# A change to a kernel

A Trainium2 kernel in raw Bass. Each change is traced through the code before it is run; then its result is given, and at the end why.

## The inputs

From the reference program:

~~~python
D_MODEL = 1024
BATCH = 1
SEQ = 512
DEPTH = 2
N_EVEN = (DEPTH + 1) // 2
N_ODD = DEPTH // 2
D_FF = 2816
MIX_WIDTH = D_MODEL
HALF = MIX_WIDTH // 2
CONV_WIDTH = 4
RG_WIDTH = HALF
RG_BLOCKS = 8
RG_BLK = RG_WIDTH // RG_BLOCKS
RG_C = 8.0
ML_HEADS = 4
ML_DH = HALF // ML_HEADS
ML_CHUNK = 64
ML_NORM_EPS = 1e-6
RK_WIDTH = HALF
RK_HEADS = 8
RK_DH = RK_WIDTH // RK_HEADS
RK_DECAY_LORA = 32
RK_A_LORA = 32
RK_G_LORA = 64
RK_NORM_EPS = 64e-5
GLA_HEADS = 4
GLA_DK = 64
GLA_DV = HALF // GLA_HEADS
GLA_GATE_LORA = 16
GLA_TAU = 16.0
GLA_CHUNK = 64
GLA_NORM_EPS = 1e-5
DEEPNORM_ALPHA = (2.0 * DEPTH) ** 0.25
DEEPNORM_BETA = (8.0 * DEPTH) ** -0.25
LN_EPS = 1e-5
EVEN_SIZES = (RG_WIDTH, RG_WIDTH, 2 * HALF, HALF, HALF, 2 * ML_HEADS)
EVEN_IN = sum(EVEN_SIZES)
RK_SIZES = (RK_WIDTH, RK_WIDTH, RK_WIDTH, RK_DECAY_LORA, RK_A_LORA, RK_G_LORA)
RK_IN = sum(RK_SIZES)
GLA_SIZES = (GLA_HEADS * GLA_DK, GLA_HEADS * GLA_DK, HALF, GLA_GATE_LORA, HALF)
GRID_W = 64
NA_KH = 8
def setup_inputs(seed=0):
    out = dict(first_inputs(seed))
    for name, value in second_inputs(seed + 1).items():
        if name != "x":
            out[name + "_2"] = value
    return out
def setup_inputs(seed=0):
    import zlib
    import numpy as np
    out = dict(_drawn_inputs(seed))
    spreads = {}
    factors = {'mem_norm_g_2': 2.716}
    for name, (base, spread) in spreads.items():
        noise = np.random.default_rng([zlib.crc32(name.encode()), seed]).standard_normal(out[name].shape)
        drawn = base * np.exp(spread * noise) if base else spread * noise
        out[name] = __import__('jax').numpy.asarray(drawn.astype(out[name].dtype))
    for name, factor in factors.items():
        out[name] = (out[name] * factor).astype(out[name].dtype)
    return out
~~~

## The kernel

This version passes the check below. Parts that the changes do not touch are left out, as marked.

~~~python
from contextlib import ExitStack, nullcontext
import numpy as np
import concourse.bass as bass
from concourse import mybir
from dataclasses import dataclass
F32 = mybir.dt.float32
F32R = mybir.dt.float32r
ALU = mybir.AluOpType
ACT = mybir.ActivationFunctionType
AX_X = mybir.AxisListType.X
P = 128
S = 512
# ... lines 13 to 16 left out
FT = DFF // P
FH = FT // 2
# ... lines 19 to 22 left out
PRIME = 4
# ... lines 24 to 35 left out
    def __init__(self, sem, base=PRIME):
        self.sem, self.base = sem, base
    def at(self, n):
        return self.base + n
# ... lines 40 to 62 left out
    at = 0
# ... lines 64 to 119 left out
    at, out = 0, {}
# ... lines 121 to 129 left out
        at = start[name]
# ... lines 131 to 163 left out
class Chain:
# ... lines 165 to 170 left out
    def wait(self, n=None):
        self.eng.wait_ge(self.sig.sem, self.sig.at(self.n if n is None else n))
# ... lines 173 to 192 left out
def program(nc, t):
# ... lines 194 to 197 left out
    with ctx:
        def sb(name, shape, dt=F32, scope=ctx):
            return scope.enter_context(nc.sbuf_tensor(name, shape, dt))
# ... lines 201 to 225 left out
        raw_loaded = [ctx.enter_context(nc.semaphore(f"raw_loaded{s}")) for s in range(2)]
# ... lines 227 to 231 left out
        hi_ready, lo_ready, chunk_used = signal("hi_ready"), signal("lo_ready"), signal("chunk_used")
# ... lines 233 to 243 left out
        rest_ready, z_ready = signal("rest_ready"), signal("z_ready")
# ... lines 245 to 269 left out
        block_hi, block_lo, block_used, block_sums = (signal(n) for n in ("block_hi", "block_lo", "block_used", "block_sums"))
# ... lines 271 to 281 left out
        def fetch(sp, n0, i, u, size):
            c, s = i * 2 + (n0 + u), (n0 + u) % 2
            sp.wait_ge(lo_ready.sem, c + (PRIME - 1))
            sp.dma_start(raw[:, s, 0:size], t["weights"][c, :, 0:size]).then_inc(raw_loaded[s], 16)
        def split_hi(act, n0, i, u, size):
            c, s = i * 2 + (n0 + u), (n0 + u) % 2
            act.wait_ge(raw_loaded[s], (half(n0, i, u) + 1) * 16)
            act.wait_ge(chunk_used.sem, c + (PRIME - 1))
            act.activation(w_hi[:, s, 0:size], raw[:, s, 0:size], ACT.Copy).then_inc(hi_ready.sem, 1)
        def split_lo(dve, n0, i, u, size):
            c, s = i * 2 + (n0 + u), (n0 + u) % 2
            dve.wait_ge(hi_ready.sem, c + (PRIME + 1))
            dve.tensor_tensor(w_lo[:, s, 0:size], raw[:, s, 0:size], w_hi[:, s, 0:size].bitcast(F32),
                              ALU.subtract).then_inc(lo_ready.sem, 1)
        def for_chunks(eng, n, body, unroll=2, peel=2):
# ... lines 297 to 305 left out
        def ahead(step, eng, n0, n, k):
            def body(i, u):
                if isinstance(i, int):
                    c = n0 + 2 * i + u + k
                    if c < n_chunks:
                        step(eng, c - c % 2, 0, c % 2, plan[c][1])
                else:
                    step(eng, n0 + k, i, u, plan[n0][1])
# ... lines 314 to 316 left out
        def linear(pe, out, s, at, kts, hi, lo, first=True, last=True, group=True):
# ... lines 318 to 341 left out
        with stage_block() as block:
            @block.sync
            def _(sp):
                for sig in (hi_ready, lo_ready, chunk_used):
                    sp.sem_inc(sig.sem, PRIME)
                sp.sem_inc(raw_loaded[0], 16)
# ... lines 348 to 374 left out
        def early_hi(act, nb, c, v):
            act.wait_ge(raw_loaded[c % 2], (c // 2 + 1) * 16)
            act.wait_ge(chunk_used.sem, PRIME + nb.gone)
            act.activation(nb.early[v][0], raw[:, c % 2, :], ACT.Copy).then_inc(hi_ready.sem, 1)
        def early_lo(dve, nb, c, v):
            dve.wait_ge(hi_ready.sem, PRIME + c + 1)
            dve.tensor_tensor(nb.early[v][1], raw[:, c % 2, :], nb.early[v][0].bitcast(F32),
                              ALU.subtract).then_inc(lo_ready.sem, 1)
        def third_hi(act, c):
            act.wait_ge(raw_loaded[c % 2], (c // 2 + 1) * 16)
# ... lines 385 to 388 left out
        def lead_vector(dve, n0):
            nb = norm[0]
            def centre(t, k):
                x = X[:, k, halves[t]]
                dve.tensor_tensor(x, x, bank[7 - t][:, 0:HS], ALU.subtract).then_inc(lead_shifted.sem, 1)
# ... lines 394 to 436 left out
        def lead_pool(pool):
            nb = norm[0]
            for q in range(2 * KT):
# ... lines 440 to 443 left out
                pool.tensor_tensor(x_lo[:, k, t], X[:, k, t], x_hi[:, k, t].bitcast(F32),
                                   ALU.subtract).then_inc(split_ready.sem, 1)
        def lead_tensor(pe, n0):
# ... lines 447 to 453 left out
            for k in range(KT):
                pe.wait_ge(split_ready.sem, split_ready.at(k + 1))
                for c in range(2):
                    if k == 0:
                        pe.wait_ge(lo_ready.sem, PRIME + n0 + c + 1)
# ... lines 459 to 477 left out
        def whole_lead_pool(pool):
            for k in range(KT):
                pool.wait_ge(rounded.sem, rounded.at(k + 1))
                pool.tensor_tensor(x_lo[:, k, :], X[:, k, :], x_hi[:, k, :].bitcast(F32),
                                   ALU.subtract).then_inc(split_ready.sem, 1)
        def whole_lead_vector(dve):
            for q in range(4):
# ... lines 485 to 488 left out
                dve.tensor_tensor(quarter(w_lo[:, 0, :], q), quarter(raw[:, 0, :], q), quarter(w_hi[:, 0, :], q).bitcast(F32),
                                  ALU.subtract).then_inc((conv_b if q < 3 else lo_ready).sem, 1)
        def whole_lead_tensor(pe, n0):
            for k in range(KT):
                if k % 2 == 0 and k < KT - 2:
                    pe.wait_ge(conv_b.sem, conv_b.at(k // 2 + 1))
                elif k == KT - 2:
                    pe.wait_ge(lo_ready.sem, PRIME + n0 + 1)
# ... lines 497 to 501 left out
        def lead_counts():
# ... lines 503 to 507 left out
            counts[f"half_psum{norm[0].p}"] += norm[0].used[0] is None
# ... lines 509 to 511 left out
        def shift_tensor(pe, acc, shift=SHIFT):
            if norm[0] is None:
# ... lines 514 to 516 left out
        def centre_vector(dve, n, scale, b, before=BEFORE, shift=SHIFT):
# ... lines 518 to 549 left out
        def half_tiles(pe, nb, tiles, hi, lo, first, c=None):
            part = lambda f, t: (lambda k: f(k)[:, halves[t]])
            for v, (s, at, ks) in enumerate(tiles):
                if c is not None:
                    pe.wait_ge(lo_ready.sem, PRIME + c + v + 1)
                linear(pe, bank[nb.banks[v]][:, 0:HS], s, at, ks, part(hi, 0), part(lo, 0), first=first, last=True,
                       group=False).then_inc(half_psum[nb.p].sem, 1)
            half_sums(pe, nb, 0)
            for v, (s, at, ks) in enumerate(tiles):
                pe.wait_ge(half_centred[nb.p].sem, half_centred[nb.p].at(v + 1))
                out, n = bank[nb.banks[v]][:, HS:S], 3
                mm = linear(pe, out, s, at, ks[:n], part(hi, 1), part(lo, 1), first=first, last=False, group=False)
                if v == 0:
                    half_stats(pe, nb, 0)
                mm = linear(pe, out, s, at + n * P, ks[n:], part(hi, 1), part(lo, 1), first=False, last=True, group=False)
                if nb.used[v] is None:
# ... lines 566 to 572 left out
        def half_residual(dve, nb, t, v):
# ... lines 574 to 577 left out
            elif nb.used[v] is None:
# ... lines 579 to 583 left out
        def half_variance(dve, nb, t):
            var = half_var[nb.p]
            dve.wait_ge(var.sem, var.at(2 * t + 1))
            dve.tensor_tensor(stats[:, 0, halves[t]], bank[7 - t][:, HS:S], stats[:, 1, halves[t]],
                              ALU.subtract).then_inc(var.sem, 1)
# ... lines 589 to 624 left out
        EARLY = dict(zsum_ready=SHIFT - 1, mean_ready=1, centred=KT - 2, square_ready=KT - 2, square_used=KT - 3,
                     part_ready=KT - 3, z_ready=KT - 2)
        LATE = dict(half_psum=2, half_shifted=2, half_centred=4, half_squared=4, half_part=4, half_means=2, half_var=4,
                    half_rstd=4)
        def swiglu(l, which):
# ... lines 630 to 633 left out
            with scope:
# ... lines 635 to 643 left out
                joined = norm[0] is not None
                lead_tiles = 2 * KT if joined else KT
                c6 = n1 + 2 * KT - 4
                nb = Boundary(l, which, 0.5 / ALPHA, (4, 5), (c6 + 2, c6 + 3), acc, accq, sq, 1 - norm[0].p if joined else 0,
                              tuple((wide(g_hi, k), wide(g_lo, k)) for k in (FH, FH + 4)), c6 + 2, True)
                h0, h1 = halves
                S0, LATE = 3, 10
# ... lines 651 to 653 left out
                def weight_block(w, j, q):
                    at = q % 4 * 512
                    return w[:, other if q < 4 or isinstance(j, int) and j == FT - 1 else own, at:at + 512]
                def raw_block(u, b):
                    return raw[:, (n0 + u) % 2, 512 * b:512 * b + 512]
                def sum_block(m):
                    return g_plain[:, 18 + m, :]
                def block_source(u, q):
                    return (raw_block(u, 2), sum_block(1), sum_block(2), sum_block(0), raw_block(u, 3), raw_block(u, 1),
                            sum_block(3))[q]
# ... lines 664 to 673 left out
                def used_of(j, q):
                    return block_used.at(-6 * S0 + q + 1) + j * 6
                def combined_of(j, n):
                    return combined.at(-5 * S0 + n) + j * 5
                with stage_block(True) as block:
                    @block.sync
                    def _(sp):
                        first = ahead(fetch, sp, n0, FT, 2)
                        second = ahead(fetch, sp, n1, 2 * KT, 2)
                        first(0, 0)
                        first(0, 1)
# ... lines 685 to 688 left out
                        with sp.Fori(1, FT // 2 - 1) as i:
                            for u in range(2):
                                first(i, u)
                        for u in range(2):
                            first(FT // 2 - 1, u)
# ... lines 694 to 697 left out
                        with sp.Fori(1, KT - 1) as i:
# ... lines 699 to 703 left out
                    def _(pe):
                        def gate_up(i, u):
                            s, j = (n0 + u) % 2, i * 2 + u
                            pe.wait_ge(lo_ready.sem, j + (PRIME + n0 + 1))
# ... lines 708 to 711 left out
                        def block_product(j, u, q):
                            if q == 6:
                                pe.wait_ge(lo_ready.sem, j + (PRIME + n0 + 1))
                            else:
                                pe.wait_ge(block_lo.sem, block_lo.at(-6 * S0 + q + 1) + j * 6)
# ... lines 717 to 730 left out
                                pe.matmul(out, wh[:, w], xl, start=False, stop=False, skip_group_check=True)
                                mm = pe.matmul(out, wl[:, w], xh, start=False, stop=k == 3, skip_group_check=True)
                            mm.then_inc((chunk_used if q == 6 else block_used).sem, 1)
                        def blocks_of(j, u):
                            for q in range(7):
                                if j is S0:
                                    if q in (1, 2):
                                        pe.wait_ge(t_low.sem, t_low.at(q))
                                    elif q in (3, 5):
                                        pe.wait_ge(t_rest.sem, t_rest.at(q // 2))
                                block_product(j, u, q)
                        def g_tile(g, first):
                            def tile(k):
                                if first and k >= FH - 1:
                                    pe.wait_ge(rest_ready.sem, rest_ready.at(k + 1))
                                return g[:, k, :]
                            return tile
                        def down(i, v, first=False):
                            for u in range(2):
                                s = (n1 + u) % 2
                                pe.wait_ge(lo_ready.sem, i * 4 + (PRIME + n1 + 2 * v + u + 1))
                                if u == 0:
                                    pe.wait_ge(z_ready.sem, z_ready.at(-1 + v) + i * 2)
                                linear(pe, bank[4 + v][:, :], s, 0, range(FH * u, FH * u + FH), g_tile(g_hi, first),
                                       g_tile(g_lo, False), first=u == 0, last=u == 1).then_inc(chunk_used.sem, 1)
                        if joined:
                            lead_tensor(pe, n0)
# ... lines 758 to 761 left out
                        blocks_of(S0, 1)
                        with pe.Fori(2, FT // 2 - 1) as i:
# ... lines 764 to 768 left out
                        down(0, 0, first=True)
                        down(0, 1)
                        with pe.Fori(1, BEFORE // 2) as i:
# ... lines 772 to 775 left out
                        for v in range(2):
                            pe.wait_ge(lo_ready.sem, PRIME + c6 + v + 1)
                            pe.wait_ge(z_ready.sem, z_ready.at(BEFORE - 1 + v))
                            linear(pe, bank[4 + v][:, :], (c6 + v) % 2, 0, range(FH, FT), g, h, last=False, group=False)\
                                .then_inc(chunk_used.sem, 1)
                        half_tiles(pe, nb, [((c6 + v) % 2, 0, range(0, FH)) for v in range(2)], g, h, False, c6 + 2)
                    @block.scalar
                    def _(act):
# ... lines 784 to 798 left out
                        def late_round(j):
# ... lines 800 to 802 left out
                            else:
                                act.wait_ge(lo_ready.sem, PRIME + n1)
# ... lines 805 to 808 left out
                        def block_high(j, u, q):
                            if q in (0, 4, 5):
                                act.wait_ge(raw_loaded[(n0 + u) % 2], half_loads(j, u))
                            else:
                                act.wait_ge(block_sums.sem, block_sums.at(-4 * S0 + (0, 2, 3, 1, 0, 0, 4)[q]) + j * 4)
                            if j is S0:
                                act.wait_ge(chunk_used.sem, PRIME + n0 + (2 if q < 4 else 3))
                            elif isinstance(j, int) and j == FT - 1 and q >= 4:
# ... lines 817 to 823 left out
                        def half_loads(j, u):
                            if isinstance(j, int):
# ... lines 826 to 833 left out
                        def body(j, u, v, early):
                            block_high(j + 1, v, 0)
                            copy_first(j, u)
                            if early:
                                round_g(j - 1, v)
                            for q in (1, 2, 3):
                                block_high(j + 1, v, q)
                            half_silu(j, u, 1)
                            block_high(j + 1, v, 4)
                            block_high(j + 1, v, 5)
                            half_silu(j, u, 0)
                            block_high(j + 1, v, 6)
# ... lines 846 to 856 left out
                        block_high(S0, 1, 0)
# ... lines 858 to 860 left out
                        block_high(S0, 1, 1)
                        t_high(3, 3)
                        block_high(S0, 1, 2)
                        block_high(S0, 1, 3)
                        t_high(4, 5)
                        silu_of(2, 0)
                        for q in (4, 5, 6):
                            block_high(S0, 1, q)
                        body(S0, 1, 0, True)
                        with act.Fori(2, LATE // 2) as i:
                            for u in range(2):
                                body(i * 2 + u, u, 1 - u, True)
                        body(LATE, 0, 1, True)
                        body(LATE + 1, 1, 0, False)
                        with act.Fori(LATE // 2 + 1, FT // 2 - 1) as i:
                            for u in range(2):
                                body(i * 2 + u, u, 1 - u, False)
# ... lines 878 to 900 left out
                        with act.Fori(1, BEFORE) as i:
# ... lines 902 to 913 left out
                    def _(dve):
# ... lines 915 to 921 left out
                        def block_low(j, u, q):
                            if q == 6:
                                dve.wait_ge(hi_ready.sem, j + (PRIME + n0 + 1))
                            else:
                                dve.wait_ge(block_hi.sem, block_hi.at(-6 * S0 + q + 1) + j * 6)
                            dve.tensor_tensor(weight_block(w_lo, j, q), block_source(u, q), weight_block(w_hi, j, q).bitcast(F32),
                                              ALU.subtract).then_inc((lo_ready if q == 6 else block_lo).sem, 1)
                        def combine(j, u, q, g):
                            if q == 1:
                                dve.wait_ge(block_used.sem, used_of(j, 1))
                                dve.wait_ge(first_copied.sem, first_copied.at(1 - S0) + j)
# ... lines 933 to 941 left out
                            elif q == 5:
                                dve.wait_ge(block_used.sem, used_of(j, 5))
                                dve.tensor_tensor(silu[:, u, h0], U2, region(u, 2), ALU.add).then_inc(combined.sem, 1)
                            elif q == 6:
                                dve.wait_ge(chunk_used.sem, j + (PRIME + n0 + 1))
                                if g is None:
                                    dve.wait_ge(rest_ready.sem, rest_ready.at(-1) + j)
                                out = prod[:, u, :] if g is None else g
                                dve.tensor_tensor(out[:, h1], U2, region(u, 3), ALU.add).then_inc(combined.sem, 1)
                                dve.wait_ge(act_ready.sem, act_ready.at(1) + j)
# ... lines 952 to 962 stand in the diff
                        if joined:
                            lead_vector(dve, n0)
                        else:
                            whole_lead_vector(dve)
                            split(0, 0)
                            rest(0, 0)
# ... lines 969 to 974 stand in the diff
                        rest(0, 1)
                        if joined:
                            dve.wait_ge(x_stored.sem, x_stored.at(32))
                        dve.tensor_tensor(T1R, T1R, X[:, 0:4, h0], ALU.subtract).then_inc(t_raw.sem, 1)
                        dve.wait_ge(t_raw.sem, t_raw.at(2))
                        dve.tensor_tensor(T2R, T2R, T1R, ALU.subtract).then_inc(t_raw.sem, 1)
                        dve.wait_ge(t_raw.sem, t_raw.at(3))
                        dve.tensor_tensor(T4R, T4R, T2R, ALU.subtract).then_inc(t_raw.sem, 1)
                        block_low(S0, 1, 0)
                        t_split(2, 1)
                        block_low(S0, 1, 1)
                        t_split(1, 2)
# ... lines 987 to 994 stand in the diff
                                body(i * 2 + u, u, 1 - u, True)
                        body(LATE, 0, 1, False)
                        body(LATE + 1, 1, 0, False)
                        with dve.Fori(LATE // 2 + 1, FT // 2 - 1) as i:
                            for u in range(2):
                                body(i * 2 + u, u, 1 - u, False)
                        j = FT - 2
                        for q in range(7):
                            combine(j, 0, q, g_plain[:, FT + j, :])
                            if q < 4:
# ... lines 1005 to 1027 left out
                        split2(BEFORE + 1, 0)
                        half_residual(dve, nb, 0, 0)
                        half_residual(dve, nb, 0, 1)
                        early_lo(dve, nb, n1 + 2 * KT, 0)
                    @block.gpsimd
                    def _(pool):
                        def low_g(j, u):
                            pool.wait_ge(rounded.sem, rounded.at(lead_tiles + 1) + j)
                            pool.tensor_tensor(g_lo[:, j, :], prod[:, u, :], g_hi[:, j, :].bitcast(F32),
                                               ALU.subtract).then_inc(rest_ready.sem, 1)
                        def late_low(j):
# ... lines 1039 to 1098 stand in the diff
                        half_part_sum(pool, nb, 0)
            counts = lead_counts()
            counts["rounded"] += FT
            n = FT - S0
            end_stage(act_ready=FT, product_ready=FT, rest_ready=FT, block_hi=6 * n, block_lo=6 * n, block_used=6 * n,
                      block_sums=4 * n, combined=5 * n, first_copied=n, t_raw=4, t_rounded=4, t_low=2, t_rest=2, **counts, **EARLY)
            if joined:
                x_stored.advance(32)
            x_back.advance(16)
            norm[0] = nb
        def part_of_output(pe, c0, i, kts, first):
            j, v = divmod(i, 2)
            c = c0 + j
            return linear(pe, bank[i][:, :], c % 2, (v * KT + kts[0]) * P, kts, *x_parts(), first=first, last=not first,
                          group=False)
        def mixer_out(l, begun, rest, ready):
# ... lines 1115 to 1118 left out
            with scope:
                nm = f"o{stage_no[0]}_"
                sq = sb(nm + "sq", [P, 2, S], F32, scope)
                sums = sb(nm + "sums", [P, 2, S], F32, scope)
# ... lines 1123 to 1126 left out
                early = tuple((early_his[:, v, :], early_los[:, v, :]) for v in range(2))
                acc, accq = sums[:, 0, :], sums[:, 1, :]
                hi, lo = x_parts()
                nb = Boundary(l, 1, 1.0 / ALPHA, (4, 5), (None, n0 + n - 1), acc, accq, sq, 1 - norm[0].p, early, n0, False)
                with stage_block(True) as block:
# ... lines 1132 to 1135 left out
                    def _(pe):
                        for j in range(n):
                            u = j % 2
                            s = (n0 + u) % 2
                            pe.wait_ge(lo_ready.sem, PRIME + n0 + j + 1)
# ... lines 1141 to 1217 left out
                def at(kb, *shape, rows=P):
                    n = int(np.prod(shape))
                    ap = arena[0:rows, kb * 256:kb * 256 + n]
                    return ap.rearrange("p (a b) -> p a b", b=shape[-1])
# ... lines 1222 to 1229 left out
        def even_project(n0, at, U, QK, O, VT, fr, rate, ucol):
# ... lines 1231 to 1241 left out
            with stage_block(True) as block:
# ... lines 1243 to 1248 left out
                def _(pe):
                    def chunk(j):
                        s, b = (n0 + j) % 2, first_bank(j)
                        pe.wait_ge(lo_ready.sem, PRIME + n0 + j + 1)
# ... lines 1253 to 1371 left out
                def _(dve):
# ... lines 1373 to 1401 left out
                    for j in range(n):
# ... lines 1403 to 1416 left out
                        elif j == RGG:
# ... lines 1418 to 1425 left out
                            dve.tensor_tensor(fr[:, 2, :], rows[:, 0, :], fr[:, 1, :], ALU.subtract).then_inc(frame_ready.sem, 1)
# ... lines 1427 to 1458 left out
        def mlstm(at, U, QK, O, VT, fr, ucol):
# ... lines 1460 to 1469 left out
            with stage_block() as block:
                @block.tensor
                def _(pe):
# ... lines 1473 to 1484 left out
                    def sums(h):
                        pe.wait_ge(h_ready.sem, h_ready.at(h))
                        for st in range(ST):
                            pe.wait_ge(masked.sem, masked.at(ST * h + st + 1))
                            pe.matmul(bank[4][:, span(st)], VT[:, st, h * P:(h + 1) * P], W[h % 2][:, st, span(st)],
                                      start=st == 0, stop=st == ST - 1)
                            mm = pe.matmul(bank[5][:, span(st)], const["ones"], W[h % 2][:, st, span(st)],
                                           start=st == 0, stop=st == ST - 1)
                        mm.then_inc(attended.sem, 1)
# ... lines 1494 to 1502 left out
                    for h in range(H4 + 1):
# ... lines 1504 to 1514 left out
                        if h == H4:
                            pe.wait_ge(lo_ready.sem, PRIME + c_next[0] + 2)
# ... lines 1517 to 1522 left out
                        if h == H4 - 1:
                            pe.wait_ge(lo_ready.sem, PRIME + c_next[0] + 1)
# ... lines 1525 to 1579 left out
                def _(dve):
# ... lines 1581 to 1607 left out
                    def centre(h):
                        hb = H[:, h % 2, :]
                        dve.wait_ge(mean_ready.sem, mean_ready.at(h + 1))
                        dve.tensor_tensor(hb, hb, bank[3][:, :], ALU.subtract).then_inc(centred.sem, 1)
# ... lines 1612 to 1636 left out
                def _(pool):
                    def low(h):
                        pool.wait_ge(rounded.sem, rounded.at(h + 1))
                        pool.tensor_tensor(x_lo[:, 4 + h, :], H[:, h % 2, :], x_hi[:, 4 + h, :].bitcast(F32),
                                           ALU.subtract).then_inc(rest_ready.sem, 1)
# ... lines 1642 to 1663 left out
                def at(kb, *shape, rows=P):
                    n = int(np.prod(shape))
                    ap = arena[0:rows, int(kb * 256):int(kb * 256) + n]
                    return ap if len(shape) == 1 else ap.rearrange("p (a b) -> p a b", b=shape[1])
# ... lines 1668 to 1675 left out
        def gla(n0, at, RK, one_less, OG, lora, scan_reset):
# ... lines 1677 to 1695 left out
            with stage_block(True) as block:
# ... lines 1697 to 1707 left out
                def _(pe):
                    def first_tile(j):
                        i, u, s = j // 2, j % 2, (n0 + j) % 2
                        pe.wait_ge(lo_ready.sem, PRIME + n0 + j + 1)
# ... lines 1712 to 1859 left out
                def _(dve):
# ... lines 1861 to 1868 left out
                    def shift(j):
                        dve.wait_ge(chunk_used.sem, PRIME + n0 + j + 1)
                        for v in range(2):
# ... lines 1872 to 1877 left out
                            last = dve.scalar_tensor_tensor(
# ... lines 1879 to 1989 left out
        def rwkv_features(n0, at, RK, one_less, KD, BI, BV, GO, last, masks, kappa, lora, reset):
# ... lines 1991 to 2000 left out
            with stage_block() as block:
                @block.sync
                def _(sp):
# ... lines 2004 to 2007 left out
                    sp.wait_ge(lo_ready.sem, PRIME + n0 + 2)
# ... lines 2009 to 2013 left out
                def _(pe):
# ... lines 2015 to 2029 left out
                    def gate_part(g):
                        c, v, q = g // 8, g // 4 % 2, g % 4
                        if g % 8 == 0:
                            pe.wait_ge(lo_ready.sem, PRIME + n0 + c + 1)
# ... lines 2034 to 2109 left out
                def _(dve):
                    ch = Chain(dve, dve_chain)
                    def early(k):
# ... lines 2113 to 2119 left out
                        dve.tensor_tensor(CP[:, k, :], CUM[:, k, :], LW[:, k, :], ALU.subtract).then_inc(frame_ready.sem, 1)
# ... lines 2121 to 2400 left out
        def rwkv_chunks(at, RK, KD, BI, BV, BD, last, strict, incl, half_centre, lora):
# ... lines 2402 to 2424 left out
            with stage_block() as block:
                @block.tensor
                def _(pe):
# ... lines 2428 to 2546 left out
                    pe.wait_ge(lo_ready.sem, PRIME + c_out + 1)
# ... lines 2548 to 2555 left out
                    pe.wait_ge(lo_ready.sem, PRIME + c_out + 2)
# ... lines 2557 to 2617 left out
                def _(pool):
# ... lines 2619 to 2629 left out
                    def low(b):
                        pool.wait_ge(rounded.sem, rounded.at(b + 1))
                        pool.tensor_tensor(x_lo[:, 0:4, tokens(b)], KD[:, :, tokens(b)], x_hi[:, 0:4, tokens(b)].bitcast(F32),
                                           ALU.subtract).then_inc(split_ready.sem, 1)
# ... lines 2634 to 2715 left out
        def next_vector(dve, work, gain, l, acc, n0):
            ln, nb = post[0] is None, post[0] or norm[0]
            def centre(t, k):
                x = X[:, k, halves[t]]
                dve.tensor_tensor(x, x, bank[7 - t][:, 0:HS], ALU.subtract).then_inc(lead_shifted.sem, 1)
# ... lines 2721 to 2733 left out
            def low(t, k):
                h = halves[t]
                dve.wait_ge(rounded.sem, rounded.at(t * KT + k + 1))
                dve.scalar_tensor_tensor(out=x_lo[:, k, h], in0=X[:, k, h], scalar=of_next(gain, l, k),
                                         in1=x_hi[:, k, h].bitcast(F32), op0=ALU.mult,
                                         op1=ALU.subtract).then_inc(split_ready.sem, 1)
            first, second = (centre, scale) if ln else (gained, residual)
# ... lines 2741 to 2776 left out
        def next_scalar(act, work, gain, l, acc, n0):
# ... lines 2778 to 2791 left out
            for t in range(2):
# ... lines 2793 to 2821 left out
                if gain and t == (0 if split_first(nb) else 1):
                    act.wait_ge(raw_loaded[n0 % 2], (n0 // 2 + 2) * 16)
                    act.wait_ge(chunk_used.sem, PRIME + n0 + (1 if nb.early[0] is None else -1))
                    act.activation(w_hi[:, n0 % 2, :], raw[:, n0 % 2, :], ACT.Copy).then_inc(hi_ready.sem, 1)
        def next_tensor(pe, acc, n0, mean_last):
# ... lines 2827 to 2835 left out
            for k in range(KT):
                pe.wait_ge(split_ready.sem, split_ready.at(k + 1))
                for c in range(2):
                    if k == 0:
                        pe.wait_ge(lo_ready.sem, PRIME + n0 + c + 1)
# ... lines 2841 to 2861 left out
        def next_counts(more=True):
# ... lines 2863 to 2889 left out
        def post_tiles(pe, nb, tiles, hi, lo, first, c=None, used=0):
            part = lambda f, t: (lambda k: f(k)[:, halves[t]])
            n = 4
            for v, (s, at, ks) in enumerate(tiles):
                if c is not None:
                    pe.wait_ge(lo_ready.sem, PRIME + c + v + 1)
# ... lines 2896 to 2960 left out
        def project_qkv(l, n0, n, Q, KM, VM, work, factor):
# ... lines 2962 to 2965 left out
            with stage_block(True) as block:
# ... lines 2967 to 2980 left out
                def _(pe):
                    def chunk(i, u, b, apart=False):
                        s = (n0 + u) % 2
                        pe.wait_ge(lo_ready.sem, i * 2 + (PRIME + n0 + u + 1))
# ... lines 2985 to 3027 left out
        def attend(l, Q, KM, VM, o_hi, o_lo, work, factor):
# ... lines 3029 to 3058 left out
            with ExitStack() as scope:
# ... lines 3060 to 3093 left out
                with stage_block() as block:
# ... lines 3095 to 3108 left out
                    def _(pe):
                        def gate_steps(lo_, hi_):
                            for q in range(lo_, hi_):
                                k, kt = q // KT, q % KT
                                c = g0 + k // 2
                                if kt == 0:
                                    if k % 2 == 0:
                                        pe.wait_ge(lo_ready.sem, PRIME + c + 1)
                                    if k >= 2:
                                        pe.wait_ge(gates_ready.sem, gates_ready.at(k - 1))
                                mm = linear(pe, bank[6 + k % 2][:, :], c % 2, (k % 2 * KT + kt) * P, [kt], hi, lo,
                                            first=kt == 0, last=kt == KT - 1)
# ... lines 3121 to 3170 left out
                        def values(p):
# ... lines 3172 to 3175 left out
                            for j in range(n):
                                for r in range(2):
                                    if kind == "d":
                                        v = VB[:, 0, j, half[r]] if j < 4 else VB[:, j - 3, y, half[r]]
                                        out, first, last = slice(0, P), j == 0, j == n - 1
                                    else:
                                        at = 64 * (2 * hp + r)
                                        v = VA[:, 4 * y + j, at:at + 64] if kind == "a" else VM[:, j % 2, at:at + 64]
                                        out, first, last = slice(j // 2 * P, j // 2 * P + P), j % 2 == 0, j % 2 == 1
# ... lines 3185 to 3187 left out
                        def branches(n):
                            j, v = divmod(n, 2)
                            c = b0 + j
                            if v == 0:
                                pe.wait_ge(lo_ready.sem, PRIME + c + 1)
# ... lines 3193 to 3224 left out
                        for j in range(NP):
                            c = n1 + j
                            u = j % 2
                            pe.wait_ge(lo_ready.sem, PRIME + c + 1)
                            if j == 0:
                                for ks in (range(KT - 2), range(KT - 2, KT)):
                                    for i in range(2):
                                        pe.wait_ge(lo_ready.sem, PRIME + c + i + 1)
                                        if i:
                                            pe.wait_ge(state_ready.sem, state_ready.at(KT - 1))
                                        for k in ks:
                                            pe.wait_ge(split_ready.sem, split_ready.at(k + 1))
                                            for v in range(2):
                                                mm = linear(pe, bank[OUT_BANKS[2 * i + v]][:, :], (c + i) % 2, (v * KT + k) * P, [k], hi, lo,
                                                            first=k == 0, last=k == KT - 1)
# ... lines 3240 to 3334 left out
                    def _(dve):
# ... lines 3336 to 3372 left out
                        def leave_out(p):
                            dve.wait_ge(o_rounded.sem, o_rounded.at(p + 1))
                            dve.tensor_tensor(into(o_lo, p), value_bank(p), into(o_hi, p).bitcast(F32),
                                              ALU.subtract).then_inc(o_ready.sem, 1)
# ... lines 3377 to 3458 left out
                    def _(pool):
# ... lines 3460 to 3477 left out
                        for n in range(KT):
                            pool.wait_ge(rounded.sem, rounded.at(n + 1))
                            pool.tensor_tensor(x_lo[:, n, :], mg[:, n % 2, :], x_hi[:, n, :].bitcast(F32),
                                               ALU.subtract).then_inc(split_ready.sem, 1)
# ... lines 3482 to 3492 left out
        def conv_ffn(l, work):
# ... lines 3494 to 3496 left out
            with ExitStack() as scope:
# ... lines 3498 to 3504 left out
                more = n1 + 2 * KT < n_chunks
                early = tuple((wide(g_hi, a), wide(g_lo, b)) for a, b in ((FH, FH), (FH + 6, FH + 4)))
# ... lines 3507 to 3510 left out
                with stage_block(True) as block:
# ... lines 3512 to 3516 left out
                    def _(pe):
# ... lines 3518 to 3523 left out
                        def up(i, u, b, apart=False):
                            s, j = (n0 + u) % 2, i * 2 + u
                            pe.wait_ge(lo_ready.sem, j + (PRIME + n0 + 1))
# ... lines 3527 to 3537 left out
                        for n in range(SPLIT):
                            for u in range(2):
                                c = n1 + 2 * n + u
                                pe.wait_ge(lo_ready.sem, PRIME + c + 1)
                                if n >= 2 and u == 0:
                                    pe.wait_ge(z_ready.sem, z_ready.at(n - 1))
                                if n == 0:
                                    pe.wait_ge(rest_ready.sem, rest_ready.at(FH if u == 0 else FT - 1))
# ... lines 3546 to 3549 left out
                        for v in range(2):
                            pe.wait_ge(lo_ready.sem, PRIME + c6 + v + 1)
# ... lines 3552 to 3556 left out
                    def _(act):
# ... lines 3558 to 3575 left out
                        def body(i, u, b):
                            split(i, u)
                            taps(i, u, b)
                            round_(i + u - 1, 1 - u)
# ... lines 3580 to 3612 left out
                    def _(dve):
# ... lines 3614 to 3643 left out
                        def body(i, u, at):
                            split(i, u)
                            factors(i, u, at)
                            product(i + u - 1, 1 - u)
                            outer(i, u, at)
# ... lines 3649 to 3669 left out
                    def _(pool):
                        def body(i, u):
                            j = i * 2 + u
                            pool.wait_ge(rounded.sem, rounded.at(2 * KT + 1) + j)
                            pool.tensor_tensor(g_lo[:, j, :], prod[:, u, :], g_hi[:, j, :].bitcast(F32),
                                               ALU.subtract).then_inc(rest_ready.sem, 1)
# ... lines 3676 to 3720 left out
        at = 64 * (b % 2)
# ... lines 3722 to 3724 left out
def lay_out_rpb(rpb):
    tile, first = np.arange(4), np.array([0, 8, 24, 32])
# ... lines 3727 to 3732 left out
        at = np.broadcast_to(kr - r + 7, seen.shape), np.where(seen, key - col + 15, 0)
# ... lines 3734 to 3772 left out
~~~

## The check

Each version is built for the chip and then run in the instruction-level simulator with its race detector on. The run must end, and the outputs must be finite and agree with the reference within bounds. A version can fail by a data race, a semaphore race, a deadlock, NaN or inf, wrong values, a read of memory that it has not written, or a refusal by the build. The simulator fills memory that was never written with NaN and refuses most reads of bytes that still belong to an earlier tile.

## Change 1, to the kernel above

~~~diff
--- before.py
+++ after.py
@@ -952,11 +952,37 @@
                                 dve.tensor_tensor(out[:, h0], silu[:, u, h0], region(u, 0), ALU.mult)
                                 dve.wait_ge(combined.sem, combined_of(j, 5))
                                 dve.tensor_tensor(out[:, h1], silu[:, u, h1], out[:, h1], ALU.mult).then_inc(product_ready.sem, 1)
-                        def body(j, u, v, early):
+                        def sums(j, u, ms):
+                            a, s1, s2, s3, s4 = raw_block(u, 2), *(sum_block(m) for m in range(4))
+                            for m in ms:
+                                if m == 0:
+                                    if isinstance(j, int):
+                                        dve.wait_ge(raw_loaded[(n0 + u) % 2], ((n0 + j) // 2 + 1) * 16)
+                                    else:
+                                        dve.wait_ge(raw_loaded[(n0 + u) % 2], (j - u) * 8 + ((n0 + u) // 2 + 1) * 16)
+                                    if j is S0:
+                                        dve.wait_ge(chunk_used.sem, PRIME + n0 + 2)
+                                    else:
+                                        dve.wait_ge(block_lo.sem, block_lo.at(-6 * S0 + 4) + (j - 1) * 6)
+                                    ins = dve.tensor_tensor(s1, raw_block(u, 0), raw_block(u, 1), ALU.add)
+                                elif m == 1:
+                                    dve.wait_ge(block_sums.sem, block_sums.at(-4 * S0 + 1) + j * 4)
+                                    ins = dve.tensor_tensor(s2, s1, a, ALU.subtract)
+                                elif m == 2:
+                                    ins = dve.tensor_tensor(s3, a, raw_block(u, 0), ALU.subtract)
+                                else:
+                                    dve.wait_ge(block_sums.sem, block_sums.at(-4 * S0 + 2) + j * 4)
+                                    if j is not S0:
+                                        dve.wait_ge(lo_ready.sem, j + (PRIME + n0))
+                                    ins = dve.tensor_tensor(s4, raw_block(u, 3), s2, ALU.subtract)
+                                ins.then_inc(block_sums.sem, 1)
+                        def body(j, u, v, early, more=True):
                             g = None if early else g_plain[:, FT + j, :]
                             for q in range(7):
                                 combine(j, u, q, g)
                                 block_low(j + 1, v, q)
+                                if q >= 3 and more:
+                                    sums(j + 2, u, (q - 3,))
                         def t_split(n, q):
                             dve.wait_ge(t_rounded.sem, t_rounded.at(n))
                             dve.tensor_tensor(T_LOW[q], T_RAW[q], T_HIGH[q].bitcast(F32), ALU.subtract).then_inc(t_low.sem, 1)
@@ -969,6 +995,7 @@
                             split(0, 1)
                         dve.wait_ge(split_ready.sem, split_ready.at(lead_tiles))
                         dve.wait_ge(chunk_used.sem, PRIME + n0 + 2)
+                        sums(S0, 1, range(4))
                         dve.tensor_tensor(T3R, T2R, T1R, ALU.subtract).then_inc(t_raw.sem, 1)
                         if joined:
                             rest(0, 0)
@@ -987,8 +1014,10 @@
                         block_low(S0, 1, 2)
                         block_low(S0, 1, 3)
                         rest(1, 0)
+                        sums(S0 + 1, 0, (0,))
                         for q in (4, 5, 6):
                             block_low(S0, 1, q)
+                            sums(S0 + 1, 0, (q - 3,))
                         body(S0, 1, 0, True)
                         with dve.Fori(2, LATE // 2) as i:
                             for u in range(2):
@@ -1039,60 +1068,26 @@
                             pool.wait_ge(rounded.sem, rounded.at(lead_tiles + 1) + j)
                             pool.tensor_tensor(g_lo[:, j, :], g_plain[:, FT + j, :], g_hi[:, j, :].bitcast(F32),
                                                ALU.subtract).then_inc(rest_ready.sem, 1)
-                        def sums(j, u, ms):
-                            a, s1, s2, s3, s4 = raw_block(u, 2), *(sum_block(m) for m in range(4))
-                            for m in ms:
-                                if m == 0:
-                                    if isinstance(j, int):
-                                        pool.wait_ge(raw_loaded[(n0 + u) % 2], ((n0 + j) // 2 + 1) * 16)
-                                    else:
-                                        pool.wait_ge(raw_loaded[(n0 + u) % 2], (j - u) * 8 + ((n0 + u) // 2 + 1) * 16)
-                                    if j is S0:
-                                        pool.wait_ge(chunk_used.sem, PRIME + n0 + 2)
-                                    else:
-                                        pool.wait_ge(block_lo.sem, block_lo.at(-6 * S0 + 4) + (j - 1) * 6)
-                                    ins = pool.tensor_tensor(s1, raw_block(u, 0), raw_block(u, 1), ALU.add)
-                                elif m == 1:
-                                    pool.wait_ge(block_sums.sem, block_sums.at(-4 * S0 + 1) + j * 4)
-                                    ins = pool.tensor_tensor(s2, s1, a, ALU.subtract)
-                                elif m == 2:
-                                    ins = pool.tensor_tensor(s3, a, raw_block(u, 0), ALU.subtract)
-                                else:
-                                    pool.wait_ge(block_sums.sem, block_sums.at(-4 * S0 + 2) + j * 4)
-                                    if j is not S0:
-                                        pool.wait_ge(lo_ready.sem, j + (PRIME + n0))
-                                    ins = pool.tensor_tensor(s4, raw_block(u, 3), s2, ALU.subtract)
-                                ins.then_inc(block_sums.sem, 1)
                         def t_split(n, q):
                             pool.wait_ge(t_raw.sem, t_raw.at(4))
                             pool.wait_ge(t_rounded.sem, t_rounded.at(n))
                             pool.tensor_tensor(T_LOW[q], T_RAW[q], T_HIGH[q].bitcast(F32), ALU.subtract).then_inc(t_rest.sem, 1)
                         def body(j, u, v, early):
-                            sums(j + 1, v, (3,))
                             if early:
                                 low_g(j - 1, v)
-                            sums(j + 2, u, (0, 1, 2))
                         if joined:
                             lead_pool(pool)
                         else:
                             whole_lead_pool(pool)
-                        sums(S0, 1, (0, 1, 2))
                         low_g(0, 0)
-                        sums(S0, 1, (3,))
                         low_g(1, 1)
                         t_split(3, 3)
                         t_split(4, 5)
-                        sums(S0 + 1, 0, (0, 1, 2))
                         body(S0, 1, 0, True)
                         with pool.Fori(2, LATE // 2) as i:
                             for u in range(2):
                                 body(i * 2 + u, u, 1 - u, True)
                         body(LATE, 0, 1, True)
-                        body(LATE + 1, 1, 0, False)
-                        with pool.Fori(LATE // 2 + 1, FT // 2 - 1) as i:
-                            for u in range(2):
-                                body(i * 2 + u, u, 1 - u, False)
-                        sums(FT - 1, 1, (3,))
                         for j in range(LATE, FT):
                             late_low(j)
                         sums_pool(pool, acc, accq, sq, KT - 2)
~~~

### Trace

**Step 1. The diff, hunk by hunk.**
- Hunk 1 (vector): adds `sums(j, u, ms)`. It reads `raw` blocks 0 to 3, writes `sum_block(0..3)` (that is `g_plain[:, 18:22, :]`), waits on `raw_loaded`, `chunk_used`, `block_lo`, `block_sums` and `lo_ready`, and increments `block_sums`. `body` gains `more=True` and calls `sums(j + 2, u, (q - 3,))` for q = 3 to 6.
- Hunk 2 (vector): adds `sums(S0, 1, range(4))` before the `T3R` subtraction.
- Hunk 3 (vector): adds `sums(S0 + 1, 0, ...)`, one part after `rest(1, 0)` and one after each of `block_low(S0, 1, 4..6)`.
- Hunk 4 (gpsimd): deletes `sums` and all its calls, plus `body(LATE + 1, ...)`, the second `Fori` and the tail `sums(FT - 1, 1, (3,))`.

**Step 2. Does `block_sums` still reach its count, once per part?**
S0 = 3, LATE = 10, FT = 2816/128 = 22. The preamble emits chunks 3 and 4. `body(3)` emits chunk 5. `Fori(2, 5)` runs j = 4 to 9 and emits 6 to 11. `body(10)` and `body(11)` emit 12 and 13. `Fori(6, 10)` runs j = 12 to 19 and emits 14 to 21. The tail with `j = FT - 2` is written out without `sums`. That is 19 chunks of 4 parts, and `end_stage` has `block_sums=4 * n` with n = 19. `more` is never passed as False, and no printed call needs it to be. The old Pool trips also covered 3 to 21.

**Step 3. Are the parts in the order the scalar engine counts?**
`block_high` waits for counts `(0,2,3,1,0,0,4)[q]`: q = 1 reads s2 (part 1, second), q = 2 reads s3 (third), q = 3 reads s1 (first), q = 6 reads s4 (fourth). The vector calls go 0, 1, 2, 3 for each chunk, and one engine makes every increment, so each threshold names one part.

**Step 4. Is each sum block free before it is overwritten?**
In `body(j)`, part 0 follows `block_low(j + 1, v, 3)` and waits `block_lo.at(-6 * S0 + 4) + (j + 1) * 6`. With j = 3 that is base - 18 + 4 + 24 = base + 10: six for chunk 3 and four for chunk 4. So blocks q = 0 to 3 of chunk 4 are split, which covers every vector read of s1, s2 and s3. The scalar reads of those blocks are covered too, because each `block_low` waited for its `block_hi`.

Part 3 overwrites s4, which `block_low(j + 1, v, 6)` reads. That is issued just before, and the wait `j + (PRIME + n0)` with argument 5 asks for chunks through n0 + 4, exactly that increment. A middle trip, j = 12: part 3 of chunk 14 waits `lo_ready` >= PRIME + n0 + 14, chunk 13 done, given by `block_low(13, ., 6)` one line earlier. The last, j = 19, waits for chunk 20, again just issued. No wait points at a later vector instruction.

**Step 5. Same-engine reads after writes.**
The Trainium skill's VectorE page warns that its pipeline drain does not make a same-engine read-after-write safe. s2 reads s1: part 1 waits `block_sums.at(-4 * S0 + 1) + j * 4`. s4 reads s2: part 3 waits for count 2. s3 reads only `raw`, whose wait was taken in part 0 on the same queue. `block_low` reads the sums after `block_hi` (`hi_ready` for s4), which itself followed `block_sums`. Each dependence has a semaphore.

**Step 6. Can the vector engine now block on a load that depends on itself?**
Part 0 of chunk j + 2 waits for `raw_loaded`. `fetch` of c waits `lo_ready` >= c + PRIME - 1, which is chunk c - 2 = j, incremented by `block_low(j, ., 6)` in `body(j - 1)`. That precedes. In a Fori trip, argument j + 2 = 2i + u + 2 gives (2i + 2) * 8 + ((n0 + u)//2 + 1) * 16, the load of chunk j + 2 in its slot.

The preamble: `sums(S0, 1, ...)` needs chunk n0 + 3, whose fetch is `first(0, 1)`, issued before the omitted sync lines. It needs chunk n0 + 1 split, implied by the `chunk_used` wait of PRIME + n0 + 2 just above. `j is S0` skips the `lo_ready` wait.

`sums(S0 + 1, 0, (0,))` needs chunk n0 + 4, hence chunk n0 + 2 split. Without `joined`, `split(0, 1)` stands earlier. With `joined`, the place is left out, but `rest(1, 0)` comes before and its name and index make it the vector part of tile 2, whose `gate_up` waits for chunk n0 + 2. Its body is left out. The sync lines 685 to 688 are also left out; whatever they do, the vector engine has waited for `x_stored.at(32)` in the joined case before this point.

**Step 7. A cycle between vector and scalar?**
Scalar `body(j)` needs sums of chunk j + 1 only; these are all issued in vector `body(j - 1)`. Vector `body(j)` needs `block_hi` of j + 1 and results of chunk j. For chunk 4, the sums are issued before vector `body(3)`, while scalar first asks for them in `body(S0, ...)`. The vector preamble waits on scalar between them are for `block_hi` and `hi_ready` of chunk 3, and scalar's chunk 3 needs only sums already issued by hunk 2. No loop of waits appears.

**Step 8. What did Pool's removed waits protect?**
`low_g(0, 0)` used to follow a Pool wait for `chunk_used` PRIME + n0 + 2. Now it has only `rounded`. In the joined case round 0 descends from `rest(0, 0)`, which stands after the vector engine's own wait for the same count, so the order survives transitively. Without `joined` there is no earlier boundary, so no early weights sit in old space. `t_split` waits `t_raw` at 4, likewise after that vector wait.

`low_g` runs 0, 1, then 2 to 9 through bodies 3 to 10; `late_low` takes 10 to 21: 22, as `rest_ready=FT` wants. The deleted bodies had `early` False and held only sums.

**Step 9. Raw buffer and late writes into g rows 18 to 21.**
The fetch of chunk c + 2 waits for `lo_ready` of c, which comes after the sums of c through `block_sums`, `hi_ready` and `block_low`. `late_round` has a wait for `lo_ready` PRIME + n1 before late rounding, after the last s4 read. The vector's late products go to `g_plain[:, FT + j, :]`, rows 32 and up.

**Step 10. Legality.**
`tensor_tensor` on SBUF F32, all operands from partition 0: legal on VectorE, and no PSUM operand is involved. The inner name `sums` could shadow an outer tensor; no printed vector line of `swiglu` uses one.

**Step 11. Weighing.**
No fault was found. The riskiest access is the write of s1 in `body`, closed by `dve.wait_ge(block_lo.sem, block_lo.at(-6 * S0 + 4) + (j - 1) * 6)` directly after the `block_low` that meets it. The remaining doubt is the joined lead's omitted split of chunk n0 + 2. The forecast is that the version passes.

Verdict before the run: it passes the check (chance of passing: 89 in 100).

### Result

The version failed with a data race.

~~~text
RaceCondition: Single-core race (core 0)
READ(f0_g_lo) without proper synchronization with prior op WRITE(f0_g_lo) which is Pool instruction #24, but this READ is only synchronized with Pool instructions through #23.
Prior Instruction I-2826 :  PL TensorTensor out=[dt.float32r@f0_g_lo_set:R[Pool_tmp_2833][[11264, 128], [1, 512]]] in=[dt.float32@f0_prod_set:[[1024, 128], [1, 512]], dt.float32@f0_g_hi_set:R[Pool_tmp_2831][[11264, 128], [1, 512]]] op=AluOpType.subtract  update:S[rest_ready]++1
Current Instruction I-985 :  PE Matmult out=[dt.float32@bank4_set:[[512, 128], [1, 512]]] in=[dt.float32r@f0_g_lo_set+4096:[[11264, 128], [1, 512]], dt.float32r@w_hi_set+1024:[[4096, 128], [1, 128]]] start_tensor_calc=False stop_tensor_calc=False tile_size=(128, 128) tile_position=(0, 0) 
~~~

## Trying a fix

The tensor engine's matmul reads `g_lo` at offset 4096, row 8 of 512 columns, while Pool instruction #24, the `low_g` subtraction writing that row, is unordered; Pool is known only through #23. In `down(0, 0, first=True)`, `tile` waits on `rest_ready` only from k = 10. Vector's last early `combine`, j = 9, waits `rest_ready.at(-1) + 9`, eight rows, so rows 0 to 7 are ordered through vector. Rows 8 and 9 were ordered through Pool's later `sums` parts: their `block_sums` increments led through the splits to `lo_ready`. The change's deletion of the Pool parts removed that path. The repair must wait for rows 8 and 9 at their reader; `tile` already holds the per-row wait. `sums` stays on vector.

~~~diff
--- before.py
+++ after.py
@@ -742,5 +742,5 @@
                         def g_tile(g, first):
                             def tile(k):
-                                if first and k >= FH - 1:
+                                if first and k >= LATE - 2:
                                     pe.wait_ge(rest_ready.sem, rest_ready.at(k + 1))
                                 return g[:, k, :]
~~~

With `LATE` = 10 the wait starts at k = 8 and asks for counts 9 and 10, exactly the `low_g` increments of rows 8 and 9. Pool makes these without needing `down`, so no new cycle or count arises, and later increments follow in Pool order. The `g_hi` call likely precedes the `g_lo` read in `linear`, as row 10 already requires. The remaining risk is another order that Pool's `sums` supplied in left-out lines. Chance of passing: 85 in 100.

The patched version passed the check.

The run confirms the cause: waiting at tiles 8 and 9 cures the fault, with no more order than those two reads need; the patched version was not run on a chip. "The repair must wait for rows 8 and 9 at their reader" is too strong: a vector wait for count 10 before a late `block_low` would reach the tensor engine through `lo_ready`. The order inside `linear` was a guess at left-out lines. `sums` stays on vector.

## Why change 1 failed

With no barrier between them, a consumer on another engine is ordered after a compute engine's write only through a count that covers that write, waited for directly or through further engines; a later increment by an instruction of the writing engine can supply this for every earlier one. Pool's `block_sums` increments, ending with `sums(FT - 1, 1, (3,))`, did so here. On a chip no wait orders the read either, and the Trainium skill's architecture page calls unsynchronised concurrent access to the same memory a real hazard. The failed version was not run on a chip.

The trace in hindsight. Step 8 is where it went wrong. It asked "What did Pool's removed waits protect?", but the deleted block also held Pool's `block_sums` increments, and the step did not ask which engine had relied on them to know that `low_g` was finished. It closed on a count, "22, as `rest_ready=FT` wants". A total shows that every write occurs, not that the tensor engine waits for it. No step visited `down` or `g_tile`, so step 11 found no fault and wrongly called the write of s1 the riskiest access.

Step 3 noted that one engine now makes every increment, and used it only for the thresholds. Step 8's claim that round 0 "descends from" `rest(0, 0)` also leaned on lines left out. The recounts of the sums and the `low_g` calls in steps 2 and 8 hold.

To carry over. When a change moves semaphore increments to another engine or deletes them, list the earlier writes and reads of the old engine that other engines learned of through those increments. For each, find a remaining wait, direct or through further engines, whose count covers it before the same bytes are read or overwritten, and add one where none is left.
